# A change to a kernel

A Trainium2 kernel in raw Bass. Each change is traced through the code before it is run; then its result is given, and at the end why.

## The inputs

From the reference program:

~~~python
D_MODEL = 1024
BATCH = 1
SEQ = 1024
DEPTH = 1
HEAD_DIM = 64
A_HEADS = 8
A_KV = 2
A_REP = A_HEADS // A_KV
A_WINDOW = 128
A_BLOCK = 128
B_HEADS = 8
B_KV = 2
B_REP = B_HEADS // B_KV
CMP_LEN = 32
CMP_STRIDE = 16
CMP_HIDDEN = 256
SEL_BLOCK = 64
SEL_TOPN = 16
SEL_Q_CHUNK = 64
B_WINDOW = 512
B_WIN_BLOCK = 128
N_BUCKETS = 32
MAX_EXACT = 16
MAX_DIST = 128
TOTAL_HEADS = A_HEADS + B_HEADS
N_GROUPS = 4
EXPERTS_PER_GROUP = 8
N_EXPERTS = N_GROUPS * EXPERTS_PER_GROUP
TOP_K_IN_GROUP = 2
EXPERT_FF = 512
MOE_BLOCK = 128
RMS_EPS = 1e-5
NEG = -1e30
FORCE = 1e9
A_QW = A_HEADS * HEAD_DIM
A_KVW = A_KV * HEAD_DIM
B_QW = B_HEADS * HEAD_DIM
B_KVW = B_KV * HEAD_DIM
IN_SIZES = (A_QW, A_KVW, A_KVW, B_QW, B_KVW, B_KVW, B_KVW, B_KVW, B_KVW, B_KVW, 3 * B_HEADS, 2 * D_MODEL)
IN_COLS = sum(IN_SIZES)
kernel_name = "hybrid_swa_sink_nsa_hier_moe"
_drawn_inputs = setup_inputs
def setup_inputs(seed: int = 0) -> dict:
    key = jax.random.key(seed)
    keys = iter(jax.random.split(key, 24))
    nrm = lambda shape, scale: jax.random.normal(next(keys), shape, jnp.float32) * scale
    L = DEPTH
    return {
        "x": nrm((BATCH, SEQ, D_MODEL), 1.0),
        "rel_bias": nrm((N_BUCKETS, TOTAL_HEADS), 0.5),
        "norm_mix": 1.0 + nrm((L, D_MODEL), 0.1),
        "w_in": nrm((L, D_MODEL, IN_COLS), D_MODEL ** -0.5),
        "a_sinks": nrm((L, A_HEADS), 0.5),
        "cmp_pos_k": nrm((L, CMP_LEN, HEAD_DIM), 0.5),
        "cmp_w1_k": nrm((L, CMP_LEN * HEAD_DIM, CMP_HIDDEN), (CMP_LEN * HEAD_DIM) ** -0.5),
        "cmp_w2_k": nrm((L, CMP_HIDDEN, HEAD_DIM), CMP_HIDDEN ** -0.5),
        "cmp_pos_v": nrm((L, CMP_LEN, HEAD_DIM), 0.5),
        "cmp_w1_v": nrm((L, CMP_LEN * HEAD_DIM, CMP_HIDDEN), (CMP_LEN * HEAD_DIM) ** -0.5),
        "cmp_w2_v": nrm((L, CMP_HIDDEN, HEAD_DIM), CMP_HIDDEN ** -0.5),
        "w_br_a": nrm((L, A_QW, D_MODEL), A_QW ** -0.5),
        "w_br_b": nrm((L, B_QW, D_MODEL), B_QW ** -0.5),
        "w_out": nrm((L, D_MODEL, D_MODEL), D_MODEL ** -0.5),
        "norm_ffn": 1.0 + nrm((L, D_MODEL), 0.1),
        "w_group": nrm((L, D_MODEL, N_GROUPS), D_MODEL ** -0.5),
        "b_group": nrm((L, N_GROUPS), 0.01),
        "w_expert": nrm((L, D_MODEL, N_EXPERTS), D_MODEL ** -0.5),
        "b_expert": nrm((L, N_EXPERTS), 0.01),
        "w1": nrm((L, N_EXPERTS, D_MODEL, EXPERT_FF), D_MODEL ** -0.5),
        "w3": nrm((L, N_EXPERTS, D_MODEL, EXPERT_FF), D_MODEL ** -0.5),
        "w2": nrm((L, N_EXPERTS, EXPERT_FF, D_MODEL), EXPERT_FF ** -0.5),
        "norm_final": 1.0 + nrm((D_MODEL,), 0.1),
    }
def setup_inputs(seed=0):
    import zlib
    import numpy as np
    out = dict(_drawn_inputs(seed))
    spreads = {}
    factors = {'a_sinks': 6.97, 'b_group': 3.968, 'b_expert': 4.384}
    for name, (base, spread) in spreads.items():
        noise = np.random.default_rng([zlib.crc32(name.encode()), seed]).standard_normal(out[name].shape)
        drawn = base * np.exp(spread * noise) if base else spread * noise
        out[name] = __import__('jax').numpy.asarray(drawn.astype(out[name].dtype))
    for name, factor in factors.items():
        out[name] = (out[name] * factor).astype(out[name].dtype)
    return out
~~~

## The kernel

This version passes the check below. Parts that the changes do not touch are left out, as marked.

~~~python
from contextlib import ExitStack
import numpy as np
import concourse.bass as bass
from concourse import mybir
F32 = mybir.dt.float32
BF16 = mybir.dt.bfloat16
I32 = mybir.dt.int32
ALU = mybir.AluOpType
ACT = mybir.ActivationFunctionType
X = mybir.AxisListType.X
P = 128
SEQ = 1024
D = 1024
DH = 64
REP = 4
WIN_BLOCKS = 4
NB = 63
NE = 32
NG = 4
EPG = NE // NG
FF = 512
TT = SEQ // P
KT = D // P
SLOTS = 64
MAXB = NE + 2 * SEQ // SLOTS
EPS = 1e-5
NEG = -1e30
SC = DH ** -0.5
GELU_C = 0.7978845608028654
AQ, AK, AV, BQ, BKC, BVC, BKS, BVS, BKW, BVW, BG, MG = 0, 512, 640, 768, 1280, 1408, 1536, 1664, 1792, 1920, 2048, 2072
VG_W = 3 * P + 24
RV = 384
# ... lines 33 to 46 left out
def attention_units():
    units = []
    for i in range(TT):
        units += [(i, "A", r, list(range(max(0, i - 1), i + 1))) for r in range(REP)]
        units += [(i, "C", 0, [0])]
        both = [REP * g + r for r in range(REP) for g in range(2)]
        units += [(i, "W", h, list(range(max(0, i - WIN_BLOCKS), i + 1))) for h in both]
        units += [(i, "S", h, list(range(i + 1))) for h in both]
    return units
def build(nc, t, out):
    ctx = ExitStack()
    def sb(name, shape, dt=F32):
        return ctx.enter_context(nc.sbuf_tensor(name, shape, dt))
    def sem(name):
        return ctx.enter_context(nc.semaphore(name))
    def scratch(name, shape):
        return nc.dram_tensor(name, shape, F32, kind="Internal").ap()
    rvec_d = scratch("rvec_d", (16, P, RV))
    h2_d = scratch("h2_d", (SEQ, D))
    rows_d = scratch("rows_d", ((MAXB + 1) * SLOTS, D))
    gates_d = scratch("gates_d", (KT, P, 2, SEQ))
    WA = sb("WA", [P, 24576])
    BA = sb("BA", [P, 25600])
    def wa(a, b, pat=None, /, **kw):
        v = WA[:, a:b]
        return v.rearrange(pat, **kw) if pat else v
    def ba(a, b, pat=None, /, **kw):
        v = BA[:, a:b]
        return v.rearrange(pat, **kw) if pat else v
# ... lines 76 to 97 left out
    PB = ba(22528, 25600, "p (b n) -> p b n", b=3)
# ... lines 99 to 105 left out
    junk = ba(23552, 24576)
    ident = sb("ident", [P, P])
    tri = sb("tri", [P, P], BF16)
    ones = sb("ones", [P, P], BF16)
# ... lines 110 to 112 left out
    pos = sb("pos", [P, 2, 16])
    w2c = sb("w2c", [P, 2, 2, DH])
    kcz = sb("kcz", [P, P])
    vcz = sb("vcz", [P, P])
# ... lines 117 to 133 left out
    PS = ctx.enter_context(nc.psum_tensor("PS", [P, 8, 512], F32))
    names = """small_in gT_in x_in0 x_in1 x_in2 x_in3 x_in4 x_in5 x_in6 x_in7 const_ready std_done xs_ready xT_ps hnT_done
# ... lines 136 to 139 left out
        hn2_done h2T_ps h2T_done log_ps log_done zero_done routed scattered wr_in
        we0 we1 we2 we3 we4 we5 we6 we7 we8 x_blk x_tr xT_evac mm1 mm3 tanh_done hid_done hT_ps hT_done y_ps y_evac y_st
        g_in0 g_in1 fin_in0 fin_in1 fin_in2 fin_in3 fin_in4 fin_in5 fin_in6 fin_in7 g_in2 g_in3 g_in4 g_in5 g_in6 g_in7 comb_std comb_done out_st0 out_st1 act_step h2_st0 h2_st1 gate_in gw_in0 gw_in1 gst0 gst1 hu_done loop_left gelu_arg tanh_gates nsink_done comb_sum gfin_in assigned route_arg route_exp route_ps masks_ready tables y_free""".split()
    S = {n: sem(n) for n in names}
# ... lines 144 to 151 left out
    NBLK = len(blocks)
    jobs = [(name, c, hf) for c, (name, _, _) in enumerate(blocks) for hf in range(2)]
    jobs = [jobs[0], jobs[2], jobs[1], jobs[3]] + [("vg", 0, i) for i in range(TT)] + jobs[4:]
    job_of = {c: j for j, (name, c, h) in enumerate(jobs) if name != "vg" and h == 1}
    units = attention_units()
    NU = len(units)
# ... lines 158 to 172 left out
    def unit_cost(u):
        return 0.9 + 0.0025 * P * len(u[3]) * (2 if u[1] == "A" else 1)
    NGT = 4 * KT
    ZPARTS = 8
# ... lines 177 to 179 left out
    for n, u in enumerate(units):
        spent += unit_cost(u)
        want = NGT * KT if n >= NU - 5 else min(NGT * KT, int(NGT * KT * spent / whole))
        here = []
        while step_no < want and (not here or step_no % KT or n == NU - 5):
            here.append(step_no)
            step_no += 1
# ... lines 187 to 190 left out
    def groups_before(n, parity):
        return (n + 1 - parity) // 2
# ... lines 193 to 196 left out
    th = ba(9728, 9984)
    hu = ba(9984, 10240)
    hv = ba(10240, 10496)
    hT = ba(10496, 10752, "p (j n) -> p j n", j=2)
    ysb = ba(10752, 11264)
    fin_h = ba(12288, 20480, "p (t n) -> p t n", t=TT)
# ... lines 203 to 208 left out
    W3 = [at(o + 4096, o + 8192, "p (k n) -> p k n", k=KT) for at, o in slot_at]
    W2 = [at(o + 8192, o + 12288, "p (k n) -> p k n", k=4) for at, o in slot_at]
    NW = len(slot_at)
    hot = WA[0:32, 8192:8960].rearrange("p (w n) -> p w n", w=2)
# ... lines 213 to 232 left out
    junk2 = ba(24576, 25600)
    def load_expert(sp, e, par, used=None):
        for j, (name, dst, k) in enumerate((("w1", W1, KT), ("w3", W3, KT), ("w2", W2, 4))):
            if used is not None:
                sp.wait_ge(S[("mm1", "mm3", "y_ps")[j]], used)
            order = "e (k p) n -> e p k n" if name == "w2" else "e (p k) n -> e p k n"
            src = t[name].rearrange(order, p=P)[bass.ds(e, 1)].rearrange("e p k n -> (e p) k n")
            sp.dma_start(dst[par][:, :, :], src).then_inc(S[f"we{3 * par + j}"], 16)
    def store_out(sp, i):
        sp.wait_ge(S["comb_done"], i + 1)
        sp.dma_start(out.rearrange("b t n -> (b t) n")[P * i:P * i + P, :], fin_o[:, i % 2, :]).then_inc(S[f"out_st{i % 2}"], 16)
    SMALL = [(tab[:, :], t["rel_bias"]),
# ... lines 245 to 250 left out
    NSMALL = len(SMALL)
    lgs = sb("lgs", [P, TT, NG + NE])
    def evacuate(eng, name, c, h, bank, copy):
        ps = PS[:, bank, :]
        tk = 512 * h
        if name in ("kc", "vc"):
            w = "kv".index(name[0])
            cut = 1 if h == 0 else 0
            for g in range(2):
                src = ps[DH * g:DH * g + DH, :]
                yield copy(c2[0:DH, w, g, tk:tk + 512], src)
                yield copy(c2[DH:P, w, g, tk - 1 + cut:tk + 511], src[:, cut:512])
        elif name in ("ka", "ks", "kw"):
            yield copy(kz[:, "asw".index(name[1]), tk:tk + 512], ps)
# ... lines 265 to 271 left out
    def group_copies(n):
        u, members = groups[n]
        i, br, h, kbs = units[u]
        ps = PS[:, 4 + n % 2, :].rearrange("p (m t) -> p m t", t=P)
        if br == "C":
            return [(pcT[:, :, :], ps)]
        if br == "A":
            return [(pT[:, SLOT0["A"] + kb, :, h, :], ps[:, 2 * kb:2 * kb + 2, :]) for kb in range(len(kbs))]
        g, r, kb0 = h // REP, h % REP, members[0][1]
        s = SLOT0[br] + kb0
        return [(pT[:, s:s + len(members), g, r, :], ps[:, 0:len(members), :])]
    def slot_free(eng, n):
        i, br = units[groups[n][0]][:2]
        if i >= 1:
            eng.wait_ge(S["pv_done"], pv_order.index((i - 1, br)) + 1)
    @block.sync
    def _(sp):
        x_k = t["x"].rearrange("b (t p) n -> (b t) p n", p=P)
        def block_weights(c):
            for j in range(2):
                sp.dma_start(ws[:, c % 6, :, 64 * j:64 * j + 64],
                             w_in_k[:, :, blocks[c][1 + j]:blocks[c][1 + j] + 64]).then_inc(S[f"w_in{c % 6}"], 16)
# ... lines 294 to 322 left out
        def gate_weights(wi):
            dt, j = wi // 2, wi % 2
            sp.dma_start(gw[:, j, :, :], w_in_k[:, :, MG + D * j + P * dt:MG + D * j + P * dt + P]) \
                .then_inc(S[f"gw_in{j}"], 16)
# ... lines 327 to 331 left out
        for n in range(NGT):
            dt, j, hf = n // 4, n // 2 % 2, n % 2
            sp.wait_ge(S["gate_act"], n + 1)
            sp.dma_start(gates_d[dt, :, j, 512 * hf:512 * hf + 512], gst[:, n % 2, :]).then_inc(S[f"gst{n % 2}"], 16)
            if hf == 1 and n // 2 + 2 < 2 * KT:
                gate_weights(n // 2 + 2)
            if n < ZPARTS:
# ... lines 339 to 344 left out
        for dt in range(KT):
# ... lines 346 to 349 left out
            for j in range(2):
                for g in range(2):
                    sp.dma_start(wbr[DH * g:DH * g + DH, b, 4 * j:4 * j + 4, :],
                                 wbr_d[j][g, :, :, P * dt:P * dt + P]).then_inc(S[f"m_in{b}"], 16)
            sp.dma_start(gin[:, b, :, :], gates_d[dt]).then_inc(S[f"m_in{b}"], 16)
# ... lines 355 to 377 left out
        sp.wait_ge(S["routed"], 1)
        def reload(e, par):
            used = sp.value_load(starts_i[0:1, bass.ds(e - NW + 1, 1)], min_val=1, max_val=MAXB)
            load_expert(sp, e, par, used)
        with sp.Fori(1, NE // NW) as e3:
            for par in range(NW):
                reload(e3 * NW + par, par)
        for e in range(NE - NE % NW, NE):
            reload(e, e % NW)
# ... lines 387 to 395 left out
    def _(pe):
        def evacuated(j):
            if j >= 4:
                pe.wait_ge(S["proj_act" if j % 2 == 0 else "proj_dve"], (j - 4) // 2 + 1)
        pe.wait_ge(S["const_ready"], 1)
        def turn_tokens(i):
            pe.wait_ge(S["xs_ready"], i + 1)
            if i >= 2:
                pe.wait_ge(S["hnT_done"], i - 1)
            for k in range(KT):
                mm = pe.transpose(PS[:, 4 + 2 * (i % 2) + k // 4, P * (k % 4):P * (k % 4) + P],
                                  xs[:, i % 2, P * k:P * k + P], ident[:, :])
            mm.then_inc(S["xT_ps"], 1)
        for i in range(4):
            turn_tokens(i)
        def hidden(w):
            pe.wait_ge(S["xblk_done"], w + 1)
            pe.wait_ge(S[f"w1_in{w}"], 16)
            for ht in range(2):
                for l in range(16):
                    mm = pe.matmul(PS[:, 6 + w, 126 * ht:126 * ht + 126], w1c[:, l, P * ht:P * ht + P],
                                   xblk[:, l, :, :], start=(l == 0), stop=(l == 15))
            mm.then_inc(S["hid_ps"], 1)
        for j, (name, c, h) in enumerate(jobs):
# ... lines 420 to 444 left out
            if j == 19:
                pe.wait_ge(S["gelu_dve"], 1)
                for ht in range(2):
                    mm = pe.matmul(PS[0:DH, 4, 0:126], w2c[:, 0, ht, :], gel[:, 2, 126 * ht:126 * ht + 126],
                                   start=(ht == 0), stop=(ht == 1))
                mm.then_inc(S["cmp_ps"], 1)
            if j == 21:
                hidden(1)
            if j == 27:
                pe.wait_ge(S["gelu_dve"], 2)
                for g in range(2):
                    for ht in range(2):
                        mm = pe.matmul(PS[0:NB, 5, DH * g:DH * g + DH],
                                       gel[:, 2, 126 * ht + NB * g:126 * ht + NB * g + NB],
                                       w2c[:, 1, ht, :], start=(ht == 0), stop=(ht == 1))
                mm.then_inc(S["cmp_ps"], 1)
        def scores(u):
# ... lines 462 to 467 left out
            if u == 0:
                pe.wait_ge(S["proj_act"], len(jobs) // 2)
                pe.wait_ge(S["proj_dve"], len(jobs) // 2)
                pe.wait_ge(S["cmp_done"], 2)
            q = slice(P * i, P * i + P)
            if br == "A":
                for g in range(2):
                    rows = slice(DH * g, DH * g + DH)
                    mm = pe.matmul(PS[:, b0 + g, 0:n], qa[rows, h, q], kz[rows, 0, k0:k0 + n], start=True, stop=True)
                mm.then_inc(S["s_ready"], 1)
# ... lines 478 to 481 left out
            else:
                w = 1 if br == "S" else 2
                for a in range(0, n, 512):
                    e = min(n, a + 512)
                    for g in range(2):
                        rows, bank = slice(DH * g, DH * g + DH), 2 * ((u + g) % 2) + a // 512
                        mm = pe.matmul(PS[:, bank, 0:e - a], qb[rows, h, q], kz[rows, w, k0 + a:k0 + e],
                                       start=True, stop=True)
                        if e == n:
                            mm.then_inc(S["s_ready"], 1)
        def turn(u):
            i, br, h, kbs = units[u]
            pe.wait_ge(S["scaled"], u + 1)
            for n in range(first_group[u], first_group[u + 1]):
                if n >= 2:
                    pe.wait_ge(S["evac_act" if n % 2 == 0 else "evac_dve"], n // 2)
                for m, (g, kb) in enumerate(groups[n][1]):
# ... lines 499 to 502 left out
                    else:
                        src = PB[:, u % 3, P * kb:P * kb + P]
                    mm = pe.transpose(PS[:, 4 + n % 2, P * m:P * m + P], src, ident[:, :])
                mm.then_inc(S["t_done"], 1)
        def values(i, br):
# ... lines 508 to 511 left out
            kbs = units[m][3]
            if br == "A" and i >= 1:
                pe.wait_ge(S["o_evac"], 2 * i)
            if br == "C":
# ... lines 516 to 518 left out
            else:
                bank, w = 7, "ASW".index(br)
                for n, kb in enumerate(kbs):
                    for g in range(2):
                        mm = pe.matmul(PS[DH * g:DH * g + DH, bank, :], v_sb[:, w, kb, DH * g:DH * g + DH],
                                       pT[:, SLOT0[br] + n, g, :, :], start=(br == "A" and n == 0),
                                       stop=(br != "A" or n == len(kbs) - 1), skip_group_check=True)
            mm.then_inc(S["pv_done"], 1)
        def gate_step(step):
            n, k = step // KT, step % KT
            dt, j, hf = n // 4, n // 2 % 2, n % 2
            if k == 0:
                if n >= 1:
                    pe.wait_ge(S["gate_act"], n)
                if hf == 0:
                    pe.wait_ge(S[f"gw_in{j}"], 16 * (dt + 1))
            mm = pe.matmul(PS[:, 6, :], gw[:, j, k, :], hnT[:, k, 512 * hf:512 * hf + 512],
                           start=(k == 0), stop=(k == KT - 1))
            if k == KT - 1:
                mm.then_inc(S["gate_in"], 1)
        for n in range(NU + 3):
            if n < NU:
                if units[n][1] in "AC" or units[n][2] < REP:
                    scores(n)
                for step in steps_at[n]:
                    gate_step(step)
            if 2 <= n < NU + 2:
                turn(n - 2)
            if n >= 3 and (n - 3) == last_of[units[n - 3][:2]]:
                values(*units[n - 3][:2])
        for dt in range(KT):
            for hf in range(2):
                pi = 2 * dt + hf
                b0 = 2 * (pi % 4)
                if pi == 0:
                    pe.wait_ge(S["o_evac"], 2 * TT)
                    pe.wait_ge(S["gate_act"], NGT)
                if pi >= 4:
                    pe.wait_ge(S["merge_dve"], pi - 3)
                if hf == 0:
                    pe.wait_ge(S[f"m_in{dt % 2}"], 80 * (dt // 2 + 1))
                sl = slice(512 * hf, 512 * hf + 512)
                for j, o in enumerate((qa, qb)):
                    for r in range(REP):
                        mm = pe.matmul(PS[:, b0 + j, :], wbr[:, dt % 2, 4 * j + r, :], o[:, r, sl],
                                       start=(r == 0), stop=(r == REP - 1))
                mm.then_inc(S["merge_ps"], 1)
        def turn_normed(i):
            pe.wait_ge(S["hn2_done"], i + 1)
            if i >= 1:
                pe.wait_ge(S["h2T_done"], i)
            for k in range(KT):
                mm = pe.transpose(PS[:, 4 + k // 4, P * (k % 4):P * (k % 4) + P], mT[:, i, k, :], ident[:, :])
            mm.then_inc(S["h2T_ps"], 1)
        def router(i):
            pe.wait_ge(S["h2T_done"], i + 1)
            if i == 0:
                pe.wait_ge(S["wr_in"], 64)
            if i >= 1:
                pe.wait_ge(S["log_done"], i)
            for k in range(KT):
                mm = pe.matmul(PS[:, 6, 0:96], h2T[:, i % 2, k, :], wr[:, k, :], start=(k == 0), stop=(k == KT - 1))
            mm.then_inc(S["log_ps"], 1)
        pe.wait_ge(S["wout_in"], 16)
        pe.wait_ge(S["merge_dve"], 2 * KT)
        for i in range(TT + 1):
            if i < TT:
                if i >= 2:
                    pe.wait_ge(S["h2_done"], i - 1)
                for n in range(2):
                    for k in range(KT):
                        mm = pe.matmul(PS[:, 2 * (i % 2) + n, :], mT[:, i, k, :], wout[:, k, 512 * n:512 * n + 512],
                                       start=(k == 0), stop=(k == KT - 1))
                    if n == 0 and i >= 1:
                        turn_normed(i - 1)
                mm.then_inc(S["out_ps"], 1)
            else:
                turn_normed(i - 1)
            if i >= 1:
                router(i - 1)
        pe.wait_ge(S["assigned"], 1)
        pe.matmul(PS[:, 0, 0:256], tri[:, :], assign[:, :], start=True, stop=True)
        pe.matmul(PS[:, 1, 0:256], ones[:, :], assign[:, :], start=True, stop=True).then_inc(S["route_ps"], 1)
        def turn_rows():
            for c in range(4):
                mm = pe.transpose(PS[:, 7, P * c:P * c + P], xin[:, P * c:P * c + P], ident[:, :])
            mm.then_inc(S["x_tr"], 1)
        pe.wait_ge(S["routed"], 1)
        pe.wait_ge(S["x_blk"], 32)
        turn_rows()
        def expert(e, nth, par):
            lo = pe.value_load(starts_i[0:1, bass.ds(e, 1)], min_val=0, max_val=MAXB)
            hi = pe.value_load(starts_i[0:1, bass.ds(e + 1, 1)], min_val=1, max_val=MAXB)
            landed = pe.snap(nth * 16)
            with pe.Fori(lo, hi) as b:
                rows_in = pe.snap(b * 32 + 64)
                pe.wait_ge(S["xT_evac"], b + 1)
                for bank, w in ((0, W1), (1, W3)):
                    pe.wait_ge(S[f"we{3 * par + bank}"], landed)
                    for k in range(KT):
                        for h in range(2):
                            mm = pe.matmul(PS[DH * h:DH * h + DH, bank, 0:256], xT[:, k, :],
                                           w[par][:, k, 256 * h:256 * h + 256], start=(k == 0), stop=(k == KT - 1))
                    mm.then_inc(S["mm1" if bank == 0 else "mm3"], 1)
                pe.wait_ge(S["hid_done"], b + 1)
                for j in range(2):
                    mm = pe.transpose(PS[:, 2, P * j:P * j + P], hv[:, P * j:P * j + P], ident[:, :])
                mm.then_inc(S["hT_ps"], 1)
                pe.wait_ge(S["x_blk"], rows_in)
                turn_rows()
                pe.wait_ge(S["hT_done"], b + 1)
                pe.wait_ge(S[f"we{3 * par + 2}"], landed)
                for f in range(4):
                    for n in range(2):
                        mm = pe.matmul(PS[DH * n:DH * n + DH, 3, :], hT[:, f % 2, SLOTS * (f // 2):SLOTS * (f // 2) + SLOTS],
                                       W2[par][:, f, 512 * n:512 * n + 512], start=(f == 0), stop=(f == 3))
                mm.then_inc(S["y_ps"], 1)
        with pe.Fori(0, NE // NW) as e3:
            for par in range(NW):
                expert(e3 * NW + par, e3 + 1, par)
        for e in range(NE - NE % NW, NE):
            expert(e, e // NW + 1, e % NW)
    @block.scalar
    def _(act):
        act.dma_start(gT[:, :], t["norm_mix"].rearrange("(k p) -> p k", p=P), allow_slow_non_contiguous=True) \
            .then_inc(S["gT_in"], 16)
        act.wait_ge(S["const_ready"], 1)
        for i in range(TT):
            act.wait_ge(S[f"x_in{i}"], 16)
            nc.scalar.activation(xsq, xt[i], ACT.Square, accum_out=stat[:, 0, i:i + 1]).then_inc(S["act_step"], 1)
            act.wait_ge(S["act_step"], i + 1)
            nc.scalar.activation(stat[:, 1, i:i + 1], stat[:, 0, i:i + 1], ACT.Sqrt, bias=eps_t[:, :],
                                 scale=1.0 / D).then_inc(S["std_done"], 1)
        for j, (name, c, h) in enumerate(jobs):
            if j % 2 == 0:
                act.wait_ge(S["proj_ps"], j + 1)
                for ins in evacuate(act, name, c, h, j % 4, nc.scalar.copy):
                    last = ins
                last.then_inc(S["proj_act"], 1)
            if j in (15, 23):
                w = 0 if j == 15 else 1
                act.wait_ge(S["gelu_arg"], w + 1)
                nc.scalar.activation(gel[:, 1, :], gel[:, 0, :], ACT.Tanh, scale=GELU_C).then_inc(S["gelu_act"], 1)
            if j == 23:
                act.wait_ge(S["proj_act"], 12)
                act.wait_ge(S["proj_dve"], 6)
                nc.scalar.activation(gates[:, :, :], gates[:, :, :], ACT.Tanh, scale=0.5).then_inc(S["tanh_gates"], 1)
        def move_group(n):
            act.wait_ge(S["t_done"], n + 1)
            slot_free(act, n)
            for dst, src in group_copies(n):
                last = nc.scalar.copy(dst, src)
            last.then_inc(S["evac_act"], 1)
        for n in range(NU + 3):
            if n < NU:
                i, br, h, kbs = units[n]
                act.wait_ge(S["front"], n + 1)
                if n >= 3:
                    act.wait_ge(S["t_done"], first_group[n - 2])
                nk = P * len(kbs)
                s0, v = 2 * (n % 2), n % 4
                if br == "A":
                    nc.scalar.activation(esk[:, v, :], esk[:, v, :], ACT.Exp)
                    for g in range(2):
                        last = nc.scalar.activation(PB[:, n % 3, nk * g:nk * g + nk], PS[:, s0 + g, 0:nk],
                                                    ACT.Exp, bias=ngm[:, v, g:g + 1], scale=SC,
                                                    accum_out=den[:, v, g:g + 1])
                elif br == "C":
                    last = nc.scalar.activation(pc[:, :, :], pc[:, :, :], ACT.Exp, scale=SC)
                else:
                    a = min(nk, 512)
                    src = PS[:, s0:s0 + 2, :].rearrange("p a n -> p (a n)")[:, 0:nk]
                    last = nc.scalar.activation(PB[:, n % 3, 0:nk], src, ACT.Exp, bias=ngm[:, v, 0:1], scale=SC,
                                                accum_out=den[:, v, 0:1])
                last.then_inc(S["exp_done"], 1)
                for m in tile_done_at.get(n, ()):
                    act.wait_ge(S["gate_in"], m + 1)
                    if m >= 2:
                        act.wait_ge(S[f"gst{m % 2}"], 16 * (m // 2))
                    nc.scalar.activation(gst[:, m % 2, :], PS[:, 6, :], ACT.Tanh, scale=0.5).then_inc(S["gate_act"], 1)
            if 2 <= n < NU + 2:
                for m in range(first_group[n - 2], first_group[n - 1]):
                    if m % 2 == 0:
                        move_group(m)
            if n >= 3 and (n - 3) == last_of[units[n - 3][:2]]:
                i, br = units[n - 3][:2]
                if br in "AS":
                    act.wait_ge(S["pv_done"], pv_order.index((i, br)) + 1)
                    act.wait_ge(S["s_ready"], last_of[(i, br)] + 1)
                    dst = (qa if br == "A" else qb)[:, :, P * i:P * i + P]
                    nc.scalar.copy(dst, PS[:, 7, :].rearrange("p (r t) -> p r t", r=REP)) \
                        .then_inc(S["o_evac"], 1)
        act.wait_ge(S["merge_ps"], 2 * KT)
        for i in range(TT + 1):
            if i >= 1:
                m = i - 1
                act.wait_ge(S["h2T_ps"], m + 1)
                if m >= 2:
                    act.wait_ge(S["log_ps"], m - 1)
                nc.scalar.copy(h2T[:, m % 2, :, :].rearrange("p (a k) n -> p a (k n)", a=2), PS[:, 4:6, :]) \
                    .then_inc(S["h2T_done"], 1)
            if i < TT:
                act.wait_ge(S["h2_done"], i + 1)
                nc.scalar.activation(junk2[:, :], h2[:, i % 2, :], ACT.Square,
                                     accum_out=stat[:, 0, i:i + 1]).then_inc(S["act_step"], 1)
                act.wait_ge(S["act_step"], TT + i + 1)
                nc.scalar.activation(stat[:, 1, i:i + 1], stat[:, 0, i:i + 1], ACT.Sqrt, bias=eps_t[:, :],
                                     scale=1.0 / D).then_inc(S["h2_std"], 1)
        act.wait_ge(S["route_arg"], 1)
        nc.scalar.activation(G4[4][:, :, :], G4[3][:, :, :], ACT.Exp)
        nc.scalar.activation(G8[5][:, :], G8[4][:, :], ACT.Exp).then_inc(S["route_exp"], 1)
# ... lines 730 to 733 left out
        def gate_and_rows(b):
            act.wait_ge(S["mm1"], b + 1)
            nc.scalar.activation(th[:, :], PS[:, 0, 0:256], ACT.Tanh, scale=0.5).then_inc(S["tanh_done"], 1)
            act.wait_ge(S["x_tr"], b + 2)
            act.wait_ge(S["mm3"], b + 1)
            nc.scalar.copy(xT_out, xT_ps).then_inc(S["xT_evac"], 1)
        def put_rows(b):
            act.wait_ge(S["y_ps"], b + 1)
            nc.scalar.copy(ysb[:, :], PS[:, 3, :]).then_inc(S["y_evac"], 1)
            act.wait_ge(S["y_evac"], b + 1)
            for n in range(2):
                act.dma_start(rows_d[bass.ds(b * SLOTS, SLOTS), 512 * n:512 * n + 512],
                              ysb[DH * n:DH * n + DH, :]).then_inc(S["y_st"], 16)
        gate_and_rows(0)
        put_rows(0)
        with act.Fori(1, total) as b:
            gate_and_rows(b)
            act.wait_ge(S["y_st"], act.snap(b * 32))
            put_rows(b)
        act.wait_ge(S["y_st"], act.snap(total * 32))
        act.sem_inc(S["loop_left"], 1)
        for i in range(TT):
# ... lines 756 to 762 left out
    def _(dve):
        steps = [0]
        def step(ins):
            steps[0] += 1
            ins.then_inc(S["dve_step"], 1)
            dve.wait_ge(S["dve_step"], steps[0])
# ... lines 769 to 783 left out
        def blocks_plus_pos(w):
            b = c2[:, w, 0, 0:1]
            src = bass.AP(b.tensor, b.offset, [list(b.ap[0]), [2, 16], [SEQ, 2], [16, NB]])
            dve.tensor_tensor(xblk[:, :, :, :], src, pos[:, w, :].unsqueeze(2).unsqueeze(3).to_broadcast([P, 16, 2, NB]),
                              ALU.add).then_inc(S["xblk_done"], 1)
        for j, (name, c, h) in enumerate(jobs):
# ... lines 790 to 818 left out
            if j == 21:
                dve.wait_ge(S["cmp_ps"], 1)
                dve.wait_ge(S["kz_zero"], 1)
                dve.tensor_scalar(kcz[0:DH, 0:NB], PS[0:DH, 4, 0:NB], 0.5, None, ALU.mult)
                dve.tensor_scalar(kcz[DH:P, DH:DH + NB], PS[0:DH, 4, NB:2 * NB], 0.5, None, ALU.mult) \
                    .then_inc(S["cmp_done"], 1)
            if j == 27:
                dve.wait_ge(S["tanh_gates"], 1)
                step(dve.tensor_scalar(gates[:, :, :], gates[:, :, :], 0.5, 0.5, ALU.mult, ALU.add))
            if j == 29:
                dve.wait_ge(S["cmp_ps"], 2)
                for g in range(2):
                    last = dve.tensor_scalar(vcz[DH * g:DH * g + NB, DH * g:DH * g + DH], PS[0:NB, 5, DH * g:DH * g + DH],
                                             0.5, None, ALU.mult)
                last.then_inc(S["cmp_done"], 1)
        dve.wait_ge(S["bias_in"], 16)
        def front(n):
# ... lines 836 to 853 left out
            else:
                s = PS[:, s0:s0 + 2, :].rearrange("p a n -> p (a n)")
                near = min(nk, 256)
                ins = dve.tensor_tensor(s[:, nk - near:nk], s[:, nk - near:nk], bias[:, 8 + h, 256 - near:256], ALU.add)
                if br == "W" and i >= WIN_BLOCKS:
                    ins = dve.tensor_tensor(s[:, 0:P], s[:, 0:P], winmask[:, :], ALU.add)
                step(ins)
# ... lines 861 to 889 left out
                        dve.wait_ge(S["t_done"], m + 1)
                        slot_free(dve, m)
                        for dst, src in group_copies(m):
                            last = dve.tensor_copy(dst, src)
                        last.then_inc(S["evac_dve"], 1)
        for pi in range(2 * KT):
            b0, m, b, sl = 2 * (pi % 4), pi % 2, pi // 2 % 2, slice(512 * (pi % 2), 512 * (pi % 2) + 512)
            dve.wait_ge(S[f"m_in{b}"], 80 * (pi // 4 + 1))
            dve.wait_ge(S["merge_ps"], pi + 1)
            for j in range(2):
                ins = dve.scalar_tensor_tensor(tmp[:, m, j, :], gin[:, b, j, sl], 1.0, PS[:, b0 + j, :],
                                               ALU.add, ALU.mult)
            step(ins)
            dt, hf = pi // 2, pi % 2
            dst = mT[:, 4 * hf:4 * hf + 4, dt, :]
            dve.tensor_tensor(dst, tmp[:, m, 0, :].rearrange("p (t n) -> p t n", n=P),
                              tmp[:, m, 1, :].rearrange("p (t n) -> p t n", n=P), ALU.add).then_inc(S["merge_dve"], 1)
        def logits(m):
            dve.wait_ge(S["log_ps"], m + 1)
            dve.tensor_tensor(lgs[:, m, :], PS[:, 6, 0:36], rbias[:, :], ALU.add).then_inc(S["log_done"], 1)
        dve.wait_ge(S["gff_in"], 16)
        dve.wait_ge(S["wr_in"], 64)
        for i in range(TT + 1):
            if i < TT:
                dve.wait_ge(S["out_ps"], i + 1)
                dve.wait_ge(S[f"xr_in{i % 2}"], 16 * (i // 2 + 1))
                if i >= 2:
                    dve.wait_ge(S[f"h2_st{i % 2}"], 16 * (i // 2))
                    dve.wait_ge(S["hn2_done"], i - 1)
                src = PS[:, 2 * (i % 2):2 * (i % 2) + 2, :].rearrange("p a n -> p (a n)")
                dve.scalar_tensor_tensor(h2[:, i % 2, :], src, 0.5, xr[:, i % 2, :], ALU.mult, ALU.add) \
                    .then_inc(S["h2_done"], 1)
                dve.wait_ge(S["h2_std"], i + 1)
                dve.wait_ge(S["h2_done"], i + 1)
                step(dve.reciprocal(stat[:, 2, i:i + 1], stat[:, 1, i:i + 1]))
                dve.scalar_tensor_tensor(mT[:, i, :, :], h2[:, i % 2, :].rearrange("p (n k) -> p k n", k=KT),
                                         stat[:, 2, i:i + 1], gff.rearrange("p (n k) -> p k n", k=KT),
                                         ALU.mult, ALU.mult).then_inc(S["hn2_done"], 1)
            if i >= 1:
                logits(i - 1)
        def first_of_max(src, scores_out, best, rev, a, b, c):
            n = rev.shape[-1]
            step(dve.tensor_reduce(best, src, X, ALU.max))
            step(dve.tensor_tensor(a, src, best.unsqueeze(2).to_broadcast([P, TT, n]), ALU.is_equal))
            step(dve.tensor_tensor(b, a, rev.unsqueeze(1).to_broadcast([P, TT, n]), ALU.mult))
            step(dve.tensor_reduce(c, b, X, ALU.max))
            step(dve.tensor_tensor(scores_out, b, c.unsqueeze(2).to_broadcast([P, TT, n]), ALU.is_equal))
        dve.wait_ge(S["tables"], 1)
        dve.wait_ge(S["log_done"], TT)
        L4, LE = lgs[:, :, 0:NG], lgs[:, :, NG:NG + NE]
        first_of_max(L4, G4[2][:, :, :], G8[0], rev4, G4[0][:, :, :], G4[1][:, :, :], G8[1])
        step(dve.tensor_tensor(G4[3][:, :, :], L4, G8[0].unsqueeze(2).to_broadcast([P, TT, NG]), ALU.subtract))
        step(dve.tensor_scalar(G4[0][:, :, :], G4[2][:, :, :], -NEG, NEG, ALU.mult, ALU.add))
        step(dve.tensor_tensor(G32[0].rearrange("p t (g e) -> p t g e", g=NG), LE.rearrange("p t (g e) -> p t g e", g=NG),
                               G4[0][:, :, :].unsqueeze(3).to_broadcast([P, TT, NG, EPG]), ALU.add))
        first_of_max(G32[0], onehot[0], G8[2], rev32, G32[1], G32[2], G8[1])
        step(dve.scalar_tensor_tensor(G32[3], onehot[0], 2 * NEG, G32[0], ALU.mult, ALU.add))
        first_of_max(G32[3], onehot[1], G8[3], rev32, G32[1], G32[2], G8[1])
        dve.tensor_tensor(assign[:, :].rearrange("p (t n) -> p t n", t=TT), onehot[0], onehot[1], ALU.add) \
            .then_inc(S["assigned"], 1)
        dve.tensor_tensor(G8[4], G8[3], G8[2], ALU.subtract).then_inc(S["route_arg"], 1)
        dve.wait_ge(S["route_exp"], 1)
        step(dve.tensor_reduce(G8[6], G4[4][:, :, :], X, ALU.add))
        step(dve.scalar_tensor_tensor(G8[7], G8[5], 1.0, G8[6], ALU.add, ALU.mult))
        step(dve.reciprocal(tokw[:, 0, :], G8[7]))
        step(dve.tensor_tensor(tokw[:, 1, :], tokw[:, 0, :], G8[5], ALU.mult))
        dve.wait_ge(S["route_ps"], 1)
        tot = PS[:, 1, 0:256].rearrange("p (t n) -> p t n", t=TT)
        step(dve.memset(offs[:, 0, :], 0.0))
        for i in range(1, TT):
            step(dve.tensor_tensor(offs[:, i, :], offs[:, i - 1, :], tot[:, i - 1, :], ALU.add))
        step(dve.tensor_tensor(cnt, offs[:, TT - 1, :], tot[:, TT - 1, :], ALU.add))
        b15 = big.rearrange("p e f -> p (e f)")[:, 0:NE * 15].rearrange("p (e f) -> p e f", e=NE)
        step(dve.tensor_tensor(b15, cnt.unsqueeze(2).to_broadcast([P, NE, 15]), lim.unsqueeze(1).to_broadcast([P, NE, 15]),
                               ALU.is_gt))
        step(dve.tensor_reduce(nblk, b15, X, ALU.add))
        step(dve.tensor_scalar(nblk, nblk, 1.0, None, ALU.add))
        step(dve.tensor_tensor(big, nblk.unsqueeze(1).to_broadcast([P, NE, NE]), upto, ALU.mult))
        step(dve.memset(starts_f[:, 0:1], 0.0))
        step(dve.tensor_reduce(starts_f[:, 1:NE + 1], big, X, ALU.add))
        step(dve.tensor_copy(starts_i[:, :], starts_f[:, :]))
        step(dve.tensor_scalar(base32, starts_f[:, 0:NE], float(SLOTS), None, ALU.mult))
        step(dve.tensor_tensor(offs[:, :, :], offs[:, :, :], base32.unsqueeze(1).to_broadcast([P, TT, NE]), ALU.add))
        step(dve.tensor_tensor(offs[:, :, :], offs[:, :, :], PS[:, 0, 0:256].rearrange("p (t n) -> p t n", t=TT), ALU.add))
        for c in range(2):
            step(dve.tensor_tensor(G32[1], onehot[c], offs[:, :, :], ALU.mult))
            step(dve.tensor_reduce(G8[8 + c], G32[1], X, ALU.add))
            step(dve.tensor_copy(slots_i[:, c, :], G8[8 + c]))
        dve.sem_inc(S["routed"], 1)
        total = dve.value_load(starts_i[0:1, NE:NE + 1], min_val=NE, max_val=MAXB)
        with dve.Fori(0, total) as b:
            dve.wait_ge(S["tanh_done"], b + 1)
            dve.scalar_tensor_tensor(hu[:, :], th[:, :], 1.0, PS[:, 0, 0:256], ALU.add, ALU.mult).then_inc(S["hu_done"], 1)
            dve.wait_ge(S["hu_done"], b + 1)
            dve.wait_ge(S["mm3"], b + 1)
            dve.scalar_tensor_tensor(hv[:, :], hu[:, :], 0.5, PS[:, 1, 0:256], ALU.mult, ALU.mult) \
                .then_inc(S["hid_done"], 1)
            dve.wait_ge(S["hT_ps"], b + 1)
            dve.tensor_copy(hT[:, :, :].rearrange("p j n -> p (j n)"), PS[:, 2, 0:256]).then_inc(S["hT_done"], 1)
        dve.wait_ge(S["gfin_in"], 16)
        def add_rows(i):
            dve.wait_ge(S[f"fin_in{i}"], 16)
            dve.wait_ge(S[f"g_in{i}"], 32)
            step(dve.scalar_tensor_tensor(fin_h[:, i, :], fin_y[:, i, 0, :], tokw[:, 0, i:i + 1], fin_h[:, i, :],
                                          ALU.mult, ALU.add))
            dve.scalar_tensor_tensor(fin_h[:, i, :], fin_y[:, i, 1, :], tokw[:, 1, i:i + 1], fin_h[:, i, :],
                                     ALU.mult, ALU.add).then_inc(S["comb_sum"], 1)
        for n in range(TT + 1):
            if n < TT:
                add_rows(n)
            if n == 0:
                continue
            i = n - 1
            m = i % 2
            dve.wait_ge(S["comb_std"], i + 1)
            step(dve.reciprocal(stat[:, 2, i:i + 1], stat[:, 1, i:i + 1]))
            if i >= 2:
                dve.wait_ge(S[f"out_st{m}"], 16 * (i // 2))
            dve.scalar_tensor_tensor(fin_o[:, m, :], fin_h[:, i, :], stat[:, 2, i:i + 1], gfin[:, :],
                                     ALU.mult, ALU.mult).then_inc(S["comb_done"], 1)
    @block.gpsimd
    def _(pool):
        steps = [0]
        def step(ins):
            steps[0] += 1
            ins.then_inc(S["pool_step"], 1)
            pool.wait_ge(S["pool_step"], steps[0])
        g = nc.gpsimd
        step(g.memset(ident[:, :], 0.0))
        step(g.memset(eps_t[:, :], EPS))
        step(g.memset(ones[:, :], 1.0))
        step(g.memset(tri[:, :], 1.0))
        step(g.memset(winmask[:, :], 0.0))
        step(g.memset(rowok[:, :], 1.0))
        step(g.memset(cmpmask[:, :, :], 0.0))
        step(g.affine_select(out=ident[:, :], in_=ident[:, :], compare_op=ALU.not_equal, fill=1.0, base=0,
                             pattern=[[-1, P]], channel_multiplier=1))
        pool.sem_inc(S["const_ready"], 1)
        for dst, src in SMALL:
            pool.dma_start(dst, src, allow_slow_non_contiguous=True).then_inc(S["small_in"], 16)
        step(g.memset(kcz[:, :], 0.0))
        step(g.memset(vcz[:, :], 0.0))
        g.memset(zeros, 0.0).then_inc(S["kz_zero"], 1)
        pool.wait_ge(S["kz_zero"], 1)
        step(g.affine_select(out=tri[:, :], in_=tri[:, :], compare_op=ALU.is_gt, fill=0.0, base=0,
                        pattern=[[1, P]], channel_multiplier=-1))
        step(g.affine_select(out=winmask[:, :], in_=winmask[:, :], compare_op=ALU.is_gt, fill=8 * NEG, base=0,
                        pattern=[[1, P]], channel_multiplier=-1))
        step(g.affine_select(out=rowok[:, :], in_=rowok[:, :], compare_op=ALU.is_ge, fill=0.0, base=-31,
                        pattern=[[0, 1]], channel_multiplier=1))
        g.affine_select(out=cmpmask[:, :, :], in_=cmpmask[:, :, :], compare_op=ALU.is_ge, fill=8 * NEG, base=-31,
                        pattern=[[P, TT], [-16, 64]], channel_multiplier=1).then_inc(S["masks_ready"], 1)
        for n, (i, br, h, kbs) in enumerate(units):
            nk, v = P * len(kbs), n % 4
            pool.wait_ge(S["back"], n + 1)
            if br == "A":
                for gg in range(2):
                    pr = PB[:, n % 3, nk * gg:nk * gg + nk]
                    last = g.tensor_scalar(pr, pr, rin[:, v, gg:gg + 1], None, ALU.mult)
            elif br == "C":
                last = g.tensor_tensor(pc[:, :, :], pc[:, :, :], rin[:, v, :].unsqueeze(2).to_broadcast([P, 8, 64]), ALU.mult)
            else:
                col = 3 * h + (1 if br == "S" else 2)
                pr = PB[:, n % 3, 0:nk]
                last = g.tensor_scalar(pr, pr, rin[:, v, 0:1], gates[:, i, col:col + 1], ALU.mult, ALU.mult)
            last.then_inc(S["scaled"], 1)
        pool.wait_ge(S["scaled"], NU)
        pool.wait_ge(S["t_done"], len(groups))
        pool.wait_ge(S["merge_ps"], 2 * KT)
        step(g.memset(wr[:, :, :], 0.0))
        pool.dma_start(wr[:, :, 0:NG], t["w_group"].rearrange("(p k) n -> p k n", p=P)).then_inc(S["wr_in"], 16)
        pool.dma_start(wr[:, :, NG:NG + NE], t["w_expert"].rearrange("(p k) n -> p k n", p=P)).then_inc(S["wr_in"], 16)
        pool.dma_start(rbias[:, 0:NG], t["b_group"].partition_broadcast(P)).then_inc(S["wr_in"], 16)
        pool.dma_start(rbias[:, NG:NG + NE], t["b_expert"].partition_broadcast(P)).then_inc(S["wr_in"], 16)
        pool.wait_ge(S["out_ps"], TT)
        step(g.iota(rev4, [[-1, NG]], base=NG, channel_multiplier=0, allow_small_or_imprecise_dtypes=True))
        step(g.iota(rev32, [[-1, NE]], base=NE, channel_multiplier=0, allow_small_or_imprecise_dtypes=True))
        step(g.iota(lim, [[SLOTS, 15]], base=SLOTS, channel_multiplier=0, allow_small_or_imprecise_dtypes=True))
        step(g.memset(upto, 1.0))
        g.affine_select(out=upto, in_=upto, compare_op=ALU.is_ge, fill=0.0, base=0,
                        pattern=[[1, NE], [-1, NE]], channel_multiplier=0).then_inc(S["tables"], 1)
        pool.wait_ge(S["routed"], 1)
        pool.wait_ge(S["zero_done"], 16 * ZPARTS)
        pool.wait_ge(S["hn2_done"], TT)
        for i in range(TT):
            for c in range(2):
                g.indirect_dma_start(rows_d[0:MAXB * SLOTS, :], bass.IndirectOffsetOnAxis(ap=slots_i[:, c, i:i + 1], axis=0),
                                     mT[:, i, :, :].rearrange("p k n -> p (k n)"), None).then_inc(S["scattered"], 16)
        pool.wait_ge(S["scattered"], 16 * 2 * TT)
        total = pool.value_load(starts_i[0:1, NE:NE + 1], min_val=NE, max_val=MAXB)
        for n in range(2):
            pool.dma_start(xin[SLOTS * n:SLOTS * n + SLOTS, :], rows_d[0:SLOTS, 512 * n:512 * n + 512]).then_inc(S["x_blk"], 16)
        with pool.Fori(0, total) as b:
            pool.wait_ge(S["x_tr"], b + 1)
            for n in range(2):
                pool.dma_start(xin[SLOTS * n:SLOTS * n + SLOTS, :],
                               rows_d[bass.ds(b * SLOTS + SLOTS, SLOTS), 512 * n:512 * n + 512]).then_inc(S["x_blk"], 16)
        pool.wait_ge(S["loop_left"], 1)
        for i in range(TT):
            for c in range(2):
                g.indirect_dma_start(fin_y[:, i, c, :], None, rows_d[0:MAXB * SLOTS, :],
                                     bass.IndirectOffsetOnAxis(ap=slots_i[:, c, i:i + 1], axis=0)).then_inc(S[f"g_in{i}"], 16)
    ctx.close()
INPUTS = ["x", "rel_bias", "norm_mix", "w_in", "a_sinks", "cmp_pos_k", "cmp_w1_k", "cmp_w2_k", "cmp_pos_v", "cmp_w1_v",
          "cmp_w2_v", "w_br_a", "w_br_b", "w_out", "norm_ffn", "w_group", "b_group", "w_expert", "b_expert", "w1", "w3",
          "w2", "norm_final"]
STACKED = [n for n in INPUTS if n not in ("x", "rel_bias", "norm_final")]
def kernel(**inputs):
# ... lines 1098 to 1102 left out
    arrays.update(bucket_hot=hot, distance_mask=mask)
    t = {}
    for n, a in arrays.items():
        ap = nc.dram_tensor(n, a.shape, mybir.dt.from_np(a.dtype), kind="ExternalInput").ap()
        t[n] = ap[0] if n in STACKED else ap
    out = nc.dram_tensor("out", (1, SEQ, D), F32, kind="ExternalOutput").ap()
# ... lines 1109 to 1112 left out
~~~

## The check

Each version is built for the chip and then run in the instruction-level simulator with its race detector on. The run must end, and the outputs must be finite and agree with the reference within bounds. A version can fail by a data race, a semaphore race, a deadlock, NaN or inf, wrong values, a read of memory that it has not written, or a refusal by the build. The simulator fills memory that was never written with NaN and refuses most reads of bytes that still belong to an earlier tile.

## Change 1, to the kernel above

~~~diff
--- before.py
+++ after.py
@@ -620,18 +620,20 @@
                             mm = pe.matmul(PS[DH * h:DH * h + DH, bank, 0:256], xT[:, k, :],
                                            w[par][:, k, 256 * h:256 * h + 256], start=(k == 0), stop=(k == KT - 1))
                     mm.then_inc(S["mm1" if bank == 0 else "mm3"], 1)
-                pe.wait_ge(S["hid_done"], b + 1)
-                for j in range(2):
-                    mm = pe.transpose(PS[:, 2, P * j:P * j + P], hv[:, P * j:P * j + P], ident[:, :])
-                mm.then_inc(S["hT_ps"], 1)
+                halves = [pe.snap(b * 2 + 1), pe.snap(b * 2 + 2)]
                 pe.wait_ge(S["x_blk"], rows_in)
                 turn_rows()
-                pe.wait_ge(S["hT_done"], b + 1)
+                for j in range(2):
+                    pe.wait_ge(S["hid_done"], halves[j])
+                    pe.transpose(PS[:, 2, P * j:P * j + P], hv[:, P * j:P * j + P], ident[:, :]).then_inc(S["hT_ps"], 1)
                 pe.wait_ge(S[f"we{3 * par + 2}"], landed)
-                for f in range(4):
-                    for n in range(2):
-                        mm = pe.matmul(PS[DH * n:DH * n + DH, 3, :], hT[:, f % 2, SLOTS * (f // 2):SLOTS * (f // 2) + SLOTS],
-                                       W2[par][:, f, 512 * n:512 * n + 512], start=(f == 0), stop=(f == 3))
+                for j in range(2):
+                    pe.wait_ge(S["hT_done"], halves[j])
+                    for h in range(2):
+                        for n in range(2):
+                            mm = pe.matmul(PS[DH * n:DH * n + DH, 3, :], hT[:, j, SLOTS * h:SLOTS * h + SLOTS],
+                                           W2[par][:, 2 * h + j, 512 * n:512 * n + 512],
+                                           start=(j == 0 and h == 0), stop=(j == 1 and h == 1))
                 mm.then_inc(S["y_ps"], 1)
         with pe.Fori(0, NE // NW) as e3:
             for par in range(NW):
@@ -982,10 +984,14 @@
             dve.scalar_tensor_tensor(hu[:, :], th[:, :], 1.0, PS[:, 0, 0:256], ALU.add, ALU.mult).then_inc(S["hu_done"], 1)
             dve.wait_ge(S["hu_done"], b + 1)
             dve.wait_ge(S["mm3"], b + 1)
-            dve.scalar_tensor_tensor(hv[:, :], hu[:, :], 0.5, PS[:, 1, 0:256], ALU.mult, ALU.mult) \
-                .then_inc(S["hid_done"], 1)
-            dve.wait_ge(S["hT_ps"], b + 1)
-            dve.tensor_copy(hT[:, :, :].rearrange("p j n -> p (j n)"), PS[:, 2, 0:256]).then_inc(S["hT_done"], 1)
+            halves = [dve.snap(b * 2 + 1), dve.snap(b * 2 + 2)]
+            for j in range(2):
+                part = slice(P * j, P * j + P)
+                dve.scalar_tensor_tensor(hv[:, part], hu[:, part], 0.5, PS[:, 1, part], ALU.mult, ALU.mult) \
+                    .then_inc(S["hid_done"], 1)
+            for j in range(2):
+                dve.wait_ge(S["hT_ps"], halves[j])
+                dve.tensor_copy(hT[:, j, :], PS[:, 2, P * j:P * j + P]).then_inc(S["hT_done"], 1)
         dve.wait_ge(S["gfin_in"], 16)
         def add_rows(i):
             dve.wait_ge(S[f"fin_in{i}"], 16)
~~~

### Trace

1. The diff, hunk by hunk.
- PE, `expert` body: the single wait `hid_done >= b + 1` and the single `hT_ps` increment go. Two snapped thresholds, `b * 2 + 1` and `b * 2 + 2`, come in.
- PE: the `x_blk` wait and `turn_rows()` (bank 7, `xin`, `x_tr`) move ahead of the hidden transposes.
- PE: each transpose `j` waits on `hid_done` for its half, writes bank 2 columns `P * j` to `P * j + P`, and increments `hT_ps`.
- PE: the down projection into bank 3 is reordered to `j`, `h`, `n`, with a wait on `hT_done` per `j`; weight index `2 * h + j`.
- DVE loop: the write of `hv` from bank 1 is split into two halves, each incrementing `hid_done`. The copy of bank 2 into `hT` is split into two, each with its own `hT_ps` wait and `hT_done` increment.

2. Counts. Trip b=0: DVE raises `hid_done` to 1 and 2; PE waits for 1 and 2 and raises `hT_ps` to 1 and 2; DVE waits for 1 and 2 and raises `hT_done` to 1 and 2; PE waits for 1 and 2. Trip b=10: thresholds 21 and 22, two increments each. For a total of 64 blocks, the last trip b=63 has 127 and 128. Each semaphore has one incrementing engine working in order, so a threshold belongs to one increment. The printed waits on these three names are all in the changed lines. The counts agree.

3. Does the reordered contraction still pair the right rows? The old loop used `hT[:, f % 2, 64 * (f // 2) ...]` with `W2[par][:, f, ...]`. With `f = 2h + j`, `f % 2 = j` and `f // 2 = h`. The new order is f = 0, 2, 1, 3. `start` is true only for j=0, h=0 and `stop` only for j=1, h=1, for each n. The two n groups write partitions 0-63 and 64-127 of bank 3, which are different quadrants, so the flags of one do not clear the other's bits. The sums match up to rounding.

4. Does moving `turn_rows()` make a cycle, or overwrite bank 7 early? PE at trip b needs `x_blk >= 32b + 64`. Pool supplies 32 before its loop and 32 more per trip after `x_tr >= b + 1`. At b=0, the turn before the loop gives `x_tr = 1`, Pool loads, `x_blk` reaches 64, and PE turns the rows to `x_tr = 2`. ACT's `gate_and_rows(0)` then has `x_tr >= 2`. Pool and this turn need nothing from `hid_done`, so there is no cycle. Bank 7's former contents were copied by ACT before `xT_evac >= b + 1`, which PE waits for at the head of the trip. The overwrite of `xT` by ACT still waits on `mm3 >= b + 1`, after both up projections. This move is closed.

5. Are `hv`, `hu` and `hT` reused safely? DVE writes `hv` columns 128-255 while PE may read columns 0-127: disjoint bytes. Transpose 1 reads the second half after `hid_done >= 2b + 2`. The next trip's `hv` writes come after DVE's wait for `hT_ps >= 2b + 2`, so both reads have ended. The next trip's copy into `hT` waits on `hT_ps >= 2b + 3`, which follows the trip-b matmuls because, by the Trainium skill's TensorE page, matmuls start and complete in program order. `hu` is written and read on DVE alone: its completion is waited for through `hu_done` before reading, and the next `hu` write comes after the `hT_ps` waits, hence after both `hid_done` increments. Bank 1 is rewritten by PE only after the `hT_done` waits, which follow both reads on DVE.

6. Are operands legal? The halves are fp32 of 128 columns, the only PSUM tensor input of the DVE multiply is bank 1, and the copy has bank 2 alone. The transposes write 512 bytes each at offsets 0 and 512 within a 2 KiB bank. `snap` of a linear expression in the loop variable has a counterpart in `rows_in`. No size grows.

7. Bank 2 within one trip. Question: what separates PE's second transpose from DVE's first copy? PE's stream is:
`pe.wait_ge(S["hid_done"], halves[0])`, transpose into `PS[:, 2, 0:128]`, `hT_ps` to 2b+1, wait `hid_done >= 2b + 2`, transpose into `PS[:, 2, 128:256]`, `hT_ps` to 2b+2.
DVE's stream is:
multiply half 0, multiply half 1 (`hid_done` 2b+2), `dve.wait_ge(S["hT_ps"], halves[0])`, `tensor_copy(hT[:, 0, :], PS[:, 2, 0:128])`, wait `hT_ps >= 2b + 2`, second copy.
The first copy needs only the first transpose. The second transpose needs only the second multiply. Neither waits for the other: the next PE wait on `hT_done` comes after the second transpose, and the `hT_ps >= 2b + 2` wait comes after the first copy.

8. Do the accesses conflict although the columns are disjoint? Both touch bank 2 over all 128 partitions, hence all four quadrants: PE writes, DVE reads. The Trainium skill's PSUM page says that two engines on the same bank and quadrant at once raise a collision, whether they touch the same bytes or disjoint columns, and that the hardware does not arbitrate. Different columns therefore do not close it.

9. Can they really coincide? At b=0, transpose 0 can run while DVE performs multiply half 1, so `hT_ps = 1` may already stand when that multiply finishes. Its completion sets `hid_done = 2` and releases transpose 1; DVE's next work is copy 0, whose wait is already met. The two are released at about the same moment. If PE is late with transpose 0 because of `turn_rows()`, then `hid_done = 2` already stands, and transpose 1 follows transpose 0 immediately while `hT_ps = 1` releases copy 0. Either order leaves the pair adjacent in time. The old code had both transposes before its one increment, and the DVE copy waited on it; that wait is what the split removed. The pair repeats at b=1 with thresholds 3 and 4 and at every later trip.

10. Other bank pairs: while DVE reads bank 1, PE writes banks 7 and 2, and ACT reads bank 7 after `x_tr` and bank 3 after `y_ps`. The old bank 3 contents are copied by ACT before the next rewrite only if a wait stands for that: ACT runs `put_rows(b)` before `gate_and_rows(b + 1)`, whose tanh feeds `hid_done` of trip b+1, so transpose and down projection of b+1 come after it. That closes.

11. Weighing: counts, values, bytes and progress hold. One fault remains, the unordered PE write and DVE read in bank 2 on every block, with near-certain overlap in time. The forecast is a PSUM bank conflict reported as a race in the first expert block.

Verdict before the run: it fails with a data race (chance of passing: 6 in 100).

### Result

The version failed with a data race.

~~~text
PsumBankConflict: PSUM bank conflict (core 0): DVE READ(PS) and the earlier PE WRITE(PS) both use PSUM bank 2, partitions 0-31, and nothing orders them: the earlier instruction is PE instruction #2230 and engine DVE is only synchronized with PE instructions through #2229.
Prior Instruction I-3520 :  PE Matmult wait:S[hid_done]>=R[PE_tmp_3517] out=[dt.float32@PS_set+1152:[[4096, 128], [1, 128]]] in=[dt.float32@ident_set:[[128, 128], [1, 128]], dt.float32@BA_set+10368:[[25600, 128], [1, 128]]] start_tensor_calc=True stop_tensor_calc=True is_transpose=True tile_size=(128, 128) tile_position=(0, 0)  update:S[hT_ps]++1
Current Instruction I-7582 : DVE TensorCopy wait:S[hT_ps]>=R[DVE_tmp_7579] out=[dt.float32@BA_set+10496:[[25600, 128], [1, 128]]] in=[dt.float32@PS_set+1024:[[4096, 128], [1, 128]]]  update:S[hT_done]++1
~~~

## Trying a fix

Steps 7 to 9 found this fault. PE's write at PS_set+1152 is the second transpose, DVE's read at PS_set+1024 the first copy: bank 2, columns 128 and 0. The first `hT_ps` increment covers only #2229, not #2230. Give the second half idle bank 4.

~~~diff
--- before.py
+++ after.py
@@ -626,5 +626,5 @@
                 for j in range(2):
                     pe.wait_ge(S["hid_done"], halves[j])
-                    pe.transpose(PS[:, 2, P * j:P * j + P], hv[:, P * j:P * j + P], ident[:, :]).then_inc(S["hT_ps"], 1)
+                    pe.transpose(PS[:, 2 + 2 * j, 0:P], hv[:, P * j:P * j + P], ident[:, :]).then_inc(S["hT_ps"], 1)
                 pe.wait_ge(S[f"we{3 * par + 2}"], landed)
                 for j in range(2):
@@ -992,5 +992,5 @@
             for j in range(2):
                 dve.wait_ge(S["hT_ps"], halves[j])
-                dve.tensor_copy(hT[:, j, :], PS[:, 2, P * j:P * j + P]).then_inc(S["hT_done"], 1)
+                dve.tensor_copy(hT[:, j, :], PS[:, 2 + 2 * j, 0:P]).then_inc(S["hT_done"], 1)
         dve.wait_ge(S["gfin_in"], 16)
         def add_rows(i):
~~~

The second transpose now writes bank 4 while the first copy reads bank 2, and each copy waits for its own transpose. Bank 4's last printed user before the loop is ACT's copy into `h2T`, which PE waits for through `h2T_done` in `router`. Later trips reuse both banks after the `hT_done` waits. Counts and space are unchanged. The remaining risk is a left-out line that uses bank 4, or a second fault hidden behind the first; both look unlikely. Chance of passing: 92 in 100.

The patched version passed the check.

The run confirms that the two lines together clear the conflict and that no second fault shows; neither line was tested alone. The patch cures the fault: the two halves share no bank, and no wait is added. It keeps the split and its overlap, and costs one further bank, idle in the printed expert loop. The printed lines show no other place to mend.

## Why change 1 failed

The PSUM page of the Trainium skill decides the case: a TensorE write and a VectorE access to one bank and quadrant at once collide even at disjoint columns, which raises error 1004, and a colliding read mostly returns wrong data. Before the change, one `hT_ps` increment after both transposes held back the whole copy. A chip run would go wrong whenever the two overlap in time; no chip run is shown.

The trace in hindsight. The forecast was right, and steps 7 to 9 decided it. Step 11's "near-certain overlap" is a timing estimate; the message says only that nothing orders the pair.

To carry over. When a PSUM handoff between two of TensorE, ScalarE and VectorE is split into parts with a semaphore step each, check whether the parts share a bank and quadrant: unless a wait orders them, the consumer's work on one part may meet the producer's work on the next, and disjoint columns do not separate them.
